# A change to a kernel

A Trainium2 kernel in raw Bass. Each change is traced through the code before it is run; then its result is given, and at the end why.

## The inputs

From the reference program:

~~~python
D_MODEL = 1024
BATCH = 1
SEQ = 2048
DEPTH = 1
DEC_BATCH = 1
DEC_SEQ = 32
PAST_LEN = 2048
CHUNK = 64
POOL_WINDOWS = (2, 4, 8, 16)
N_POOL_GROUPS = 4
POOL_GROUP_DIM = 128
POOL_WIDTH = N_POOL_GROUPS * POOL_GROUP_DIM
POOL_OUT_GROUP = D_MODEL // N_POOL_GROUPS
POOL_BUF = max(POOL_WINDOWS) - 1
N_HEADS = 8
N_KV_HEADS = 2
HEAD_DIM = 64
Q_GROUP = N_HEADS // N_KV_HEADS
ATTN_WIDTH = N_HEADS * HEAD_DIM
KV_WIDTH = N_KV_HEADS * HEAD_DIM
WINDOW = 128
WINDOW_CHUNKS = WINDOW // CHUNK
ROPE_DIM = HEAD_DIM // 4
ROPE_THETA = 500000.0
D_FF = 4 * D_MODEL
RMS_EPS = 1e-6
IN_WIDTH = POOL_WIDTH + ATTN_WIDTH + 2 * KV_WIDTH + 2 * D_MODEL
kernel_name = "hybrid_pool_swa_sink_streaming_step"
_drawn_inputs = setup_inputs
def setup_inputs(seed: int = 0) -> dict:
    key = jax.random.key(seed)
    ks = jax.random.split(key, 20)
    f32 = jnp.float32
    kv_buf = min(WINDOW, PAST_LEN)
    n = lambda k, s, sc: jax.random.normal(k, s, f32) * sc
    return {
        "x_prompt": n(ks[0], (BATCH, SEQ, D_MODEL), 1.0),
        "x_sample": n(ks[1], (DEC_BATCH, DEC_SEQ, D_MODEL), 1.0),
        "cache_k": n(ks[2], (DEPTH, DEC_BATCH, kv_buf, N_KV_HEADS, HEAD_DIM), 1.0),
        "cache_v": n(ks[3], (DEPTH, DEC_BATCH, kv_buf, N_KV_HEADS, HEAD_DIM), 1.0),
        "state_pool": n(ks[4], (DEPTH, DEC_BATCH, POOL_BUF, POOL_WIDTH), 1.0),
        "norm_mix": 1.0 + n(ks[5], (DEPTH, D_MODEL), 0.02),
        "w_in": n(ks[6], (DEPTH, D_MODEL, IN_WIDTH), D_MODEL ** -0.5),
        "sinks": n(ks[7], (DEPTH, N_HEADS), 0.5),
        "w_pool": n(ks[8], (DEPTH, N_POOL_GROUPS, POOL_GROUP_DIM, POOL_OUT_GROUP), POOL_GROUP_DIM ** -0.5),
        "pool_scale": 1.0 + n(ks[9], (DEPTH, D_MODEL), 0.02),
        "w_attn_up": n(ks[10], (DEPTH, ATTN_WIDTH, D_MODEL), ATTN_WIDTH ** -0.5),
        "w_out": n(ks[11], (DEPTH, D_MODEL, D_MODEL), D_MODEL ** -0.5),
        "norm_mlp": 1.0 + n(ks[12], (DEPTH, D_MODEL), 0.02),
        "w_up": n(ks[13], (DEPTH, D_MODEL, D_FF), D_MODEL ** -0.5),
        "w_down": n(ks[14], (DEPTH, D_FF, D_MODEL), D_FF ** -0.5),
        "norm_final": 1.0 + n(ks[15], (D_MODEL,), 0.02),
    }
def setup_inputs(seed=0):
    import zlib
    import numpy as np
    out = dict(_drawn_inputs(seed))
    spreads = {}
    factors = {'sinks': 8.0, 'pool_scale': 6.159, 'norm_mlp': 3.367, 'norm_final': 2.844}
    for name, (base, spread) in spreads.items():
        noise = np.random.default_rng([zlib.crc32(name.encode()), seed]).standard_normal(out[name].shape)
        drawn = base * np.exp(spread * noise) if base else spread * noise
        out[name] = __import__('jax').numpy.asarray(drawn.astype(out[name].dtype))
    for name, factor in factors.items():
        out[name] = (out[name] * factor).astype(out[name].dtype)
    return out
~~~

## The kernel

This version passes the check below. Parts that the changes do not touch are left out, as marked.

~~~python
from contextlib import ExitStack
import numpy as np
import concourse.bass as bass
from concourse import mybir
F32 = mybir.dt.float32
F32R = mybir.dt.float32r
ALU = mybir.AluOpType
ACT = mybir.ActivationFunctionType
AX = mybir.AxisListType.X
P = 128
D = 1024
KD = D // P
SEQ, DEC = 2048, 32
TB = 512
NB = SEQ // TB
# ... lines 16 to 19 left out
NJ = 4
# ... lines 21 to 28 left out
CMAX = TB + DEC
# ... lines 30 to 56 left out
WS = CMAX // 2
SB = NB - 1
QW = 4 * P
PAIRS = 4
# ... lines 61 to 86 left out
def build(nc, x_blocks, x_last, weights, consts, vectors, tables, state_s, kcache_t, vcache, kold, vold,
          y_blocks, y_last, k_new, v_new, p_new, k_old_out, v_old_out, ks_new, vs_new, ps_new):
    with ExitStack() as ctx:
        def sem(name):
            return ctx.enter_context(nc.semaphore(name))
        class Signal:
            def __init__(self, name, items):
                self.sem = sem(name)
                self.count = {item: n + 1 for n, item in enumerate(items)}
        def cols(b):
            return CMAX if b == SB else TB
# ... lines 98 to 100 left out
        def region(size):
            at = top[0]
            top[0] = at + (size + 31) // 32 * 32
            return at
        def place(name, shape, at, dt=F32):
            return nc.alloc_sbuf_tensor_at(name, shape, dt, offset=at)
        def own(name, shape, dt=F32):
            return place(name, shape, region(4 * int(np.prod(shape[1:]))), dt)
        n7_bytes = 7 * PAIRS * HT * 4
        n_bytes = KD * CMAX * 4
        hT = own("hT", [P, KD, CMAX])
        at_x = region(KD * CMAX * 4)
# ... lines 113 to 123 stand in the diff
        columns = own("columns", [P, 7, 4])
        carry, carry_s, state = (own(n, [P, G, 16]) for n in ("carry", "carry_s", "state"))
        assert top[0] <= 229344
        nH, nL = place("nH", [P, KD, CMAX], at_n, F32R), place("nL", [P, KD, CMAX], at_n + n_bytes, F32R)
        n_tail = at_n + 2 * n_bytes
        rope = place("rope", [P, 2, CMAX], n_tail)
        qbuf = place("qbuf", [P, NJ * CMAX], n_tail + 8 * CMAX)
        pr = place("pr", [P, 2, 4 * P], n_tail + 24 * CMAX)
        prT = place("prT", [P, 2, 4 * P], n_tail + 24 * CMAX + 4096)
        n7H, n7L = (place(f"n7{x}", [P, 7, PAIRS, HT], at_n + i * n7_bytes, F32R) for i, x in enumerate("HL"))
        midH, midL = place("midH", [P, KD, CMAX], at_m, F32R), place("midL", [P, KD, CMAX], at_m + n_bytes, F32R)
        m_tail = at_m + 2 * n_bytes
        attH, attL = (place(f"att{x}", [P, NJ, CMAX], m_tail + i * 16 * CMAX, F32R) for i, x in enumerate("HL"))
        vA = place("vA", [P, NT, P], m_tail + 32 * CMAX)
        vS = place("vS", [KEYS_S, P], m_tail + 32 * CMAX + 2048)
        kcT = place("kcT", [P, CH], m_tail + 32 * CMAX + 2560)
        m7H, m7L = (place(f"m7{x}", [P, 7, PAIRS, HT], at_m + i * n7_bytes, F32R) for i, x in enumerate("HL"))
        last_bytes = 7 * PAIRS * WS * 4
# ... lines 142 to 144 left out
        nlH, nlL = (place(f"nl{x}", [P, 7, PAIRS, WS], at_n_last + i * last_bytes, F32R) for i, x in enumerate("HL"))
        mlH, mlL = (place(f"ml{x}", [P, 7, PAIRS, WS], at_m_last + i * last_bytes, F32R) for i, x in enumerate("HL"))
        half_bytes = RING * QW * 4
        wring = place("wring", [P, RING, 2, QW], at_w, F32R)
        wm = [place(f"wm{h}", [P, 2, 2, WIDTH], at_w + h * half_bytes, F32R) for h in range(2)]
        xbs = [place(f"xb{h}", [P, 3, XWMAX], at_w + h * half_bytes) for h in range(2)]
        diffs = [place(f"diff{h}", [P, XWMAX], at_w + h * half_bytes + 12 * XWMAX) for h in range(2)]
# ... lines 152 to 157 stand in the diff
        fsq = place("fsq", [P, 4, WS], at_z)
        wsum = [place("wsum0", [P, 4, QW], m_tail), place("wsum1", [P, 4, QW], n_tail + 8 * CMAX)]
        wsplit = [place("wsplit0", [P, 3, 2, QW], m_tail + 4 * QW * 4, F32R),
                  place("wsplit1", [P, 3, 2, QW], at_w + half_bytes, F32R)]
# ... lines 162 to 175 left out
        auxA = ctx.enter_context(nc.psum_tensor("auxA", [P, 2, 512], F32))
        auxB = ctx.enter_context(nc.psum_tensor("auxB", [P, 2, 512], F32))
        def pview(t, b):
            return t[:, 0:2, 0:WS] if b == SB else t[:, 0:1, 0:TB]
        def sview(ap, b):
            return ap[:, 0:cols(b)].rearrange("p (s n) -> p s n", s=2 if b == SB else 1)
        def f(ap):
            return ap.bitcast(F32)
        def wide(b):
            return WS if b == SB else HT
# ... lines 186 to 193 left out
        def z(b, j, lo, hi, step=1):
            return (zl if b == SB else zt)[:, j % 2, lo:hi:step, :]
# ... lines 196 to 204 left out
        y_out = [sem(f"y_out{i}") for i in range(KD // 2)]
# ... lines 206 to 216 left out
        blocks = range(NB)
        later = range(1, NB)
        norms = [("x", 0)]
        for b in blocks:
            norms += [("h", b)] + ([("x", b + 1)] if b + 1 < NB else []) + [("f", b)]
        def tile_at(kind, b, k):
            if kind == "x" or (kind, b) == ("h", 0):
                return k
            return ORD[k] if kind == "h" or b == 0 else FK[k]
# ... lines 226 to 231 stand in the diff
        s_nH = Signal("gained_high", [(*n, k) for n in plain for k in range(KD)])
        s_nL = Signal("gained_low", [(*n, k) for n in plain for k in range(KD)])
        s_rc, s_fc = sem("inverse_copied"), sem("half_inverse_copied")
        s_fl, s_fly = sem("last_tiles_gained"), sem("last_tiles_normed")
        s_tab = Signal("angles_scaled", [(b,) for b in blocks])
        s_y = Signal("y_normed", [(b, k) for b in blocks for k in range(KD)])
# ... lines 238 to 292 left out
        s_fsum, s_froot, s_fr = (Signal(f"half_{n}", [(0,), (1,)]) for n in ("squares_summed", "root_taken", "root_inverted"))
        s_fg = Signal("half_gained", [(GAINED_AT[k],) for k in sorted(GAINED_AT)])
        s_fy = Signal("first_half_normed", [(GAINED_AT[k],) for k in sorted(GAINED_AT)])
        def wait(eng, signal, *item):
            eng.wait_ge(signal.sem, signal.count[item])
# ... lines 298 to 354 left out
        def inverse(kind):
            return acc if kind == "f" else rms
        def squares_bank(kind, b):
            return (kind, b) not in (("x", 0), ("h", 0))
        def squares(kind, b, k):
            if (kind, b) == ("x", 0):
                return sview(hT[:, k, :], b)
            if (kind, b) == ("f", 0) and k > 0:
                return prod[k % 2][:, 1:2, :]
            if squares_bank(kind, b):
                return sview(acc, b) if k == 0 else pview(auxA, b) if b == SB else auxA[:, 1:2, :]
            return sview(sq[:, k % 2, :], b)
        def half(ap, side):
# ... lines 368 to 373 stand in the diff
            return half(acc, side) if m == 0 else fsq[:, square_place(side, m), :]
        block = ctx.enter_context(nc.Block())
        @block.sync
        def _(sp):
            def raw_place_free(*item):
                for before in raw_free[item]:
                    wait_split_low(sp, *before)
                    if before[0] == "plain":
                        wait(sp, s_S, before[2] // 2)
            def load_mixer_unit(b, i):
                raw_place_free("mix", b, i)
                w, slot = unit_width(i), raw_at["mix", b, i]
                sp.dma_start(raw[:, slot // 2, 0:w], weights[unit_row(b, i), :, 0:w]).then_inc(raw_in[slot], 16)
            def load_plain_unit(n):
                raw_place_free("plain", 0, n)
                slot = raw_at["plain", 0, n]
                sp.dma_start(raw[:, slot // 2, :], weights[plain_row(n), :, :]).then_inc(raw_in[slot], 16)
            def load_raw_token(b, t):
# ... lines 392 to 394 left out
                if r in (1, 2, 4):
                    tile, lo = (j + PAIRS, QW) if r == 4 else (j, (r - 1) * QW)
                    src = weights[mlp_row(ph // 2, ph % 2, tile), :, lo:lo + QW]
                else:
                    src = sums_d[ph * PAIRS + j, :, SUM[r], :]
                sp.dma_start(rawq[:, slot, :], src).then_inc(raw_in[slot], 16)
            def load_split_token(b, t):
                ph, (j, r) = t // NT7, pair_product(b, t)
                if t < 4:
                    wait(sp, s_pL, b, G - 1)
                else:
                    wait_product(sp, b, M_MLP - 2 + (t - 4) // 2)
                at = SPLIT_PHASES.index(ph) * PAIRS + j
                slot = ring_slot(b, t)
                sp.dma_start(f(wring[:, slot, :, :]), split_d[at, :, SUM[r], :, :]).then_inc(ring_in[slot], 16)
            def load_rope(b):
                if b > 0:
                    wait(sp, s_q, b - 1, NJ)
                sp.dma_start(rope[:, :, 0:cols(b)], tables[:, :, b * TB:b * TB + cols(b)]).then_inc(rope_in, 16)
            sp.dma_start(vec[:, :], vectors).then_inc(vec_in, 16)
            load_mixer_unit(0, 0)
            for k in range(KD):
                sp.dma_start(xT[:, k, 0:TB], x_blocks[0, :, k, :]).then_inc(x_first[k], 16)
            load_mixer_unit(0, 1)
            sp.dma_start(cst[:, :], consts).then_inc(const_in, 16)
# ... lines 420 to 422 left out
            sp.dma_start(state[:, :, :], state_s).then_inc(sample_in, 16)
            sp.dma_start(k_old_out, kold).then_inc(copy_out, 16)
            sp.dma_start(v_old_out, vold).then_inc(copy_out, 16)
# ... lines 426 to 429 left out
            for n in range(2 * KD * NQ):
                load_plain_unit(n)
                if n == 3:
                    wait(sp, s_h, 0, KD - 1)
                    sp.dma_start(xT[:, :, 0:TB], x_blocks[1, :, :, :]).then_inc(x_in, 16)
            for b in later:
                for i in range(RAW if b > 1 else 0, M_MLP):
                    load_mixer_unit(b, i)
                    if (b, i) == (SB, RAW):
                        wait_token(sp, b - 1, TOKENS - 1)
                        sp.dma_start(kcT[:, :], kcache_t).then_inc(sample_in, 16)
                        sp.dma_start(vS[DEC:KEYS_S, :], vcache).then_inc(sample_in, 16)
                if b == 1:
                    for s in range(2):
                        sp.wait_ge(set_out[s], set_count[PHASES * PAIRS - 2 + s])
                ahead = 0
                for t in range(-RING, TOKENS):
                    for r in raw_tokens(b, ahead, t + 14):
                        if b < SB and r >= TOKENS - NT7 + 21:
                            wait_token(sp, b, TOKENS - NT7 + 8)
# ... lines 450 to 453 left out
                    if b + 1 < NB and 0 <= t < NT7 and t % 3 == 2 and t // 3 < KD:
                        k = t // 3
                        if k == 0:
                            wait(sp, s_h, b, KD - 1)
                        src = x_last[:, k, :] if b + 1 == SB else x_blocks[b + 1, :, k, :]
                        sp.dma_start(xT[:, k, 0:cols(b + 1)], src).then_inc(x_in, 16)
                    if b + 1 < NB and t == TOKENS - NT7 + 13:
                        wait_token(sp, b, TOKENS - NT7 - 1)
                        load_rope(b + 1)
                    if b + 1 < NB and t in (TOKENS - 16, TOKENS - 12, TOKENS - 8, TOKENS - 4):
                        load_mixer_unit(b + 1, (t - TOKENS + 16) // 4)
            sp.wait_ge(copy_out, 32)
            for part in (0, 2, 1, 3):
# ... lines 467 to 472 stand in the diff
        def _(pe):
            def stream(out, b, lhs, rhs, first, last):
                for s, lo, hi in ((0, 0, WS), (1, WS, CMAX)) if b == SB else ((0, 0, TB),):
                    ins = nc.tensor.matmul(out[:, s, 0:hi - lo], lhs, rhs[:, lo:hi], start=first, stop=last)
                return ins
            def three(out, b, wslot, off, high, low, k, first, last):
                wh, wl = wslot[:, 0, off:off + P], wslot[:, 1, off:off + P]
                stream(out, b, wh, high[:, k, :], first, False)
                stream(out, b, wh, low[:, k, :], False, False)
                return stream(out, b, wl, high[:, k, :], False, last)
            def product(b, i, high, low, nk, before_k=None):
                wslot = wm[HALF[b]][:, i % 2]
                for k in range(nk):
                    if before_k:
                        before_k(k)
                    ins = three(prod[i % 2], b, wslot, k * P, high, low, k, k == 0, k == nk - 1)
# ... lines 489 to 502 left out
            def mixer_product(b, i):
                kind, m = PLAN[b][i]
                wait_split_low(pe, "mix", b, i)
                high, low, nk = {"ao": (attH, attL, NJ), "out": (midH, midL, KD)}.get(kind, (nH, nL, KD))
# ... lines 507 to 515 left out
                def before(k):
                    if i == 0:
                        wait(pe, s_nL, "x", b, k)
                    if i == M_OUT:
                        wait(pe, s_mL, b, k)
# ... lines 521 to 546 stand in the diff
                    wait(pe, s_root, "f", b - 1)
                else:
                    wait(pe, s_root, "x", b)
                    pe.wait_ge(const_in, 16)
                for t in range(NT):
                    ins = nc.tensor.transpose(auxA[:, 1, t * P:(t + 1) * P], work[:, 1, t * P:(t + 1) * P], ident)
                if b == SB:
                    ins = nc.tensor.transpose(auxA[0:DEC, 0, 0:P], work[:, 1, TB:CMAX], ident)
                ins.then_inc(s_vt.sem, 1)
            def scores(b, c):
# ... lines 557 to 563 left out
                for g in range(KV):
                    rows, bank = slice(g * HD, (g + 1) * HD), auxA[:, g, :]
# ... lines 566 to 647 left out
            def token(b, ph, k, kps):
# ... lines 649 to 682 left out
                high, low = m7(b) if down else n7(b)
                for kp in kps:
# ... lines 685 to 689 left out
                    xh, xl = high[:, QUAD[r], kp, :], low[:, QUAD[r], kp, :]
# ... lines 691 to 695 left out
            def phase(b, ph):
                every = (0, 1, 2, 3)
                if ph % 2:
                    for kps in ((0, 1), (2,), (3,)):
                        for k in range(6):
                            token(b, ph, k, kps)
# ... lines 702 to 708 stand in the diff
                        token(b, ph, k, (3,))
                else:
                    for k in range(6):
                        token(b, ph, k, every)
                    if ph == 2 and b + 1 < NB:
                        sum_squares("x", b + 1)
# ... lines 715 to 731 left out
        def _(act):
            def copy(out, in_, scale=1.0):
                return nc.scalar.activation(out, in_, ACT.Copy, scale=scale)
            def split_high(b, i):
                wait_raw(act, "mix", b, i)
                w = unit_width(i)
                copy(wm[HALF[b]][:, i % 2, 0, 0:w], raw[:, raw_at["mix", b, i] // 2, 0:w]).then_inc(w_high, 1)
            def split_high_plain(n):
                wait_raw(act, "plain", 0, n)
                copy(wm[0][:, n % 2, 0, :], raw[:, raw_at["plain", 0, n] // 2, :]).then_inc(w_high, 1)
            def split_high_token(b, t):
                wait_raw(act, "tok", b, t)
                copy(wring[:, ring_slot(b, t), 0, :], rawq[:, raw_at["tok", b, t], :]).then_inc(w_high, 1)
            def square(kind, b, k, src):
                at = norms.index((kind, b))
                if squares_bank(kind, b):
                    if k == 0:
                        wait(act, s_sum, *norms[at - 1])
                    if (kind, b, k) == ("f", 0, 0):
                        act.wait_ge(s_rc, 1)
                    if k >= 3 and (kind, b) == ("f", 0):
                        wait(act, s_acc, kind, b, k - 2)
                    elif k >= 2 and (kind, b) != ("f", 0):
                        wait(act, s_acc, kind, b, k - 1)
                elif at and k >= 2:
                    wait(act, s_acc, kind, b, max(1, k - 2))
                elif at:
# ... lines 759 to 764 stand in the diff
                nc.scalar.activation(sview(to, b), pview(auxA, b), ACT.Sqrt, bias=eps,
                                     scale=1.0 / D).then_inc(s_root.sem, 1)
            def gained_high(kind, b, k):
                src, gain = (xT, g_mix) if kind == "x" else (hT, g_mlp)
                copy(nH[:, k, 0:cols(b)], src[:, k, 0:cols(b)], gain[:, k:k + 1]).then_inc(s_nH.sem, 1)
            def exps(b, c):
                wait(act, s_negm, b, c)
                n, w = (KV, KEYS_S) if c == NC else (4, P)
                for i in range(n):
                    at = i % (n // KV) * w
                    nc.scalar.activation(pr[:, c % 2, i * w:(i + 1) * w], auxA[:, i * KV // n, at:at + w], ACT.Exp,
                                         bias=negm[:, i:i + 1], scale=SCALE, accum_out=rsum[:, i:i + 1])
                nc.scalar.activation(esink[:, 0:n], sinkd[:, 0:n], ACT.Exp).then_inc(s_exp.sem, 1)
            def copy_probs(b, c):
                wait(act, s_pt, b, c)
                if c == NC:
                    copy(prT[0:KEYS_S, 0, 0:2 * P], auxB[0:KEYS_S, 1, 0:2 * P]).then_inc(s_ptS.sem, 1)
                else:
                    copy(prT[:, c % 2, :], auxB[:, 1, :]).then_inc(s_ptS.sem, 1)
            def attn_high(b, c):
                wait(act, s_pv, b, c)
                w = DEC if c == NC else CH
                copy(attH[:, :, c * CH:c * CH + w],
                     auxB[:, 0, 0:NJ * w].rearrange("p (j n) -> p j n", j=NJ)).then_inc(s_aH.sem, 1)
            def merged_high(b, m):
                wait(act, s_mrg, b, m)
                copy(midH[:, m, 0:cols(b)], hT[:, m, 0:cols(b)], 0.5).then_inc(s_mH.sem, 1)
            def pooled_high(b, g):
                wait(act, s_p, b, g)
                diff = diffs[1 - HALF[b]]
                ins = copy(midH[:, POOLED + g, 0:TB], diff[:, 16:XW])
# ... lines 796 to 798 left out
            def store_y(b, part):
                wait(act, s_y, b, 2 * part + 1)
                ks = slice(2 * part, 2 * part + 2)
                dst = y_last[:, ks, :] if b == SB else y_blocks[b, :, ks, :]
                act.dma_start(dst, hT[:, ks, 0:cols(b)]).then_inc(y_out[part], 16)
            def gain_pair(b, m):
# ... lines 805 to 810 left out
                copy(to, halves(hT[:, m, 0:cols(b)]), g_mlp[:, m:m + 1]).then_inc(s_g.sem, 1)
            def gain_pair_high(b, m):
                j = m % PAIRS
                if m < PAIRS:
                    wait(act, s_gT1, b, j)
                    copy(n7(b)[0][:, 0:2, j, :], z(b, j, 1, 3)).then_inc(s_gH2.sem, 1)
                else:
                    wait(act, s_gT4, b, j)
                    copy(n7(b)[0][:, 2:7, j, :], z(b, j, 3, 8)).then_inc(s_gH5.sem, 1)
            def step(b, i):
# ... lines 821 to 830 left out
                if kind == "qkv" and m <= NJ:
                    if m >= 2:
                        wait(act, s_q, b, m - 2)
                    copy(sview(work[:, m % 2, :], b), pview(prod[i % 2], b)).then_inc(s_tmp.sem, 1)
# ... lines 835 to 869 left out
                if i == 6:
# ... lines 871 to 875 left out
                    copy(vA[:, :, :], auxA[:, 1, :].rearrange("p (t f) -> p t f", t=NT)).then_inc(s_vA.sem, 1)
# ... lines 877 to 896 left out
            def sums_high(p):
                st, split = p % 2, p // PAIRS in SPLIT_PHASES
                wait(act, s_S, p)
                if split:
                    copy(wsplit[st][:, :, 0, :], wsum[st][:, 0:3, :]).then_inc(s_SH.sem, 1)
# ... lines 902 to 930 left out
            def plain_down(q):
                for i in range(KD):
# ... lines 933 to 941 left out
                    if q == NQ - 1:
                        gained_high("x", 1, i)
                        if i == 0:
                            act.wait_ge(relu_done, hid(q, KD - 1))
                            wait(act, s_tab, 1)
                            copy(rms[:, 0:TB], acc[:, 0:TB]).then_inc(s_rc, 1)
# ... lines 948 to 955 left out
            def copy_p1(b, q, j):
# ... lines 957 to 962 left out
                copy(z(b, j, 1, 2), bank_a(b, j).unsqueeze(1)).then_inc(s_z1.sem, 1)
            def copy_p5(b, q, j):
                copy(z(b, j, 3, 4), bank_c(b, j).unsqueeze(1)).then_inc(s_z2.sem, 1)
            def copy_u2(b, q, j):
                copy(z(b, j, 0, 1), bank_a(b, j).unsqueeze(1)).then_inc(s_z0.sem, 1)
# ... lines 968 to 976 left out
            def high5(b, q, j):
                wait(act, s_T2, b, q, j)
                copy(m7(b)[0][:, 0:5, j, :], z(b, j, 1, 6)).then_inc(s_H5.sem, 1)
            def high2(b, q, j):
                wait(act, s_T4, b, q, j)
                copy(m7(b)[0][:, 5:7, j, :], z(b, j, 6, 8)).then_inc(s_H2.sem, 1)
# ... lines 983 to 987 left out
            def up_step(b, q, k):
# ... lines 989 to 1005 left out
                    copy_p5(b, q, 3)
                if k == 20:
                    copy_u2(b, q, 2)
# ... lines 1009 to 1014 stand in the diff
                    square_z01(b, q, 0)
                if k == 11:
                    square_z2(b, q, 0)
# ... lines 1018 to 1044 left out
            def square_half(side, m):
                j = m % PAIRS
                if m == 0:
                    wait(act, s_sum, "h", SB)
# ... lines 1049 to 1060 left out
                nc.scalar.activation(half_square(side, m), half(hT[:, m, :], side), ACT.Square).then_inc(s_fs.sem, 1)
            def gain_half(m):
                copy(half(hT[:, m, :], 0), half(hT[:, m, :], 0), g_fin[:, m:m + 1]).then_inc(s_fg.sem, 1)
            def root_half(side):
                act.wait_ge(s_fsum.sem, s_fsum.count[side,])
# ... lines 1066 to 1071 left out
            def down_step(b, q, k):
                weights_ahead(b, (2 * q + 1) * NT7 + k)
                if q == 0 and b + 1 < NB and k % 3 == 2 and k // 3 < KD:
# ... lines 1075 to 1079 left out
                if b + 1 < NB:
# ... lines 1081 to 1101 left out
                act.wait_ge(x_first[k], 16)
                gained_high("x", 0, k)
            split_high(0, 1)
            for k in range(KD):
# ... lines 1106 to 1111 stand in the diff
                    root("h", 0)
                    sums_high(0)
                    for q in range(NQ):
                        plain_up(q)
# ... lines 1116 to 1122 left out
                        wait_token(act, b, (2 * q + 1) * NT7 + k)
                        down_step(b, q, k)
            for m in LATE_TILES:
                copy(half(hT[:, m, :], 1), half(hT[:, m, :], 1), g_fin[:, m:m + 1]).then_inc(s_fl, 1)
# ... lines 1127 to 1133 stand in the diff
                act.wait_ge(y_out[part], 16 * NB + (32 if part == 2 else 16))
            act.wait_ge(kv_out, 64)
            act.wait_ge(pool_out, 32)
        @block.vector
        def _(dve):
            tt, stt = nc.vector.tensor_tensor, nc.vector.scalar_tensor_tensor
            chain = [0]
            def link(ins):
                chain[0] += 1
                ins.then_inc(vec_chain, 1)
                dve.wait_ge(vec_chain, chain[0])
            def low(out, x, high):
                return tt(out, x, f(high), ALU.subtract)
            def split_low(b, i):
                w, wslot = unit_width(i), wm[HALF[b]]
                dve.wait_ge(w_high, split_no["mix", b, i])
                low(wslot[:, i % 2, 1, 0:w], raw[:, raw_at["mix", b, i] // 2, 0:w], wslot[:, i % 2, 0, 0:w]).then_inc(w_low, 1)
            def split_low_plain(n):
                dve.wait_ge(w_high, split_no["plain", 0, n])
                low(wm[0][:, n % 2, 1, :], raw[:, raw_at["plain", 0, n] // 2, :], wm[0][:, n % 2, 0, :]).then_inc(w_low, 1)
            def split_low_token(b, t):
                dve.wait_ge(w_high, split_no["tok", b, t])
                slot = wring[:, ring_slot(b, t)]
                low(slot[:, 1, :], rawq[:, raw_at["tok", b, t], :], slot[:, 0, :]).then_inc(w_low, 1)
            def add_square(kind, b, k):
                wait(dve, s_sq, kind, b, k)
                total = sview(acc, b)
                if k == 1:
                    tt(total, squares(kind, b, 0), squares(kind, b, 1), ALU.add).then_inc(s_acc.sem, 1)
# ... lines 1163 to 1168 stand in the diff
                nc.vector.reciprocal(r, r).then_inc(s_r.sem, 1)
            def invert_part(kind, b, part):
                w = cols(b) // NT
                r = inverse(kind)[:, part * w:(part + 1) * w]
                wait(dve, s_root, kind, b)
# ... lines 1174 to 1176 left out
            def gained_low(kind, b, k):
                src, gain = (xT, g_mix) if kind == "x" else (hT, g_mlp)
                wait(dve, s_nH, kind, b, k)
                n = cols(b)
                stt(out=nL[:, k, 0:n], in0=src[:, k, 0:n], scalar=gain[:, k:k + 1], in1=f(nH[:, k, 0:n]),
                    op0=ALU.mult, op1=ALU.subtract).then_inc(s_nL.sem, 1)
            def scale_angles(b):
                dve.wait_ge(rope_in, 16 * (b + 1))
                wait(dve, s_r, "x", b)
                table = rope[:, :, 0:cols(b)]
                tt(table, table, (acc if b == 1 else rms)[:, 0:cols(b)].unsqueeze(1).to_broadcast([P, 2, cols(b)]),
                   ALU.mult).then_inc(s_tab.sem, 1)
            def final(b, k):
                stt(out=hT[:, k, 0:cols(b)], in0=hT[:, k, 0:cols(b)], scalar=g_fin[:, k:k + 1],
                    in1=acc[:, 0:cols(b)], op0=ALU.mult, op1=ALU.mult).then_inc(s_y.sem, 1)
            def rotate(b, i):
                n = cols(b)
# ... lines 1194 to 1268 left out
            def gain_pair(b, m):
                j, pos = m % PAIRS, ORD.index(m)
                wait(dve, s_g, b, m)
                if m < PAIRS:
# ... lines 1273 to 1279 left out
                    low(n7(b)[1][:, 0:2, j, :], z(b, j, 1, 3), n7(b)[0][:, 0:2, j, :]).then_inc(s_gL2.sem, 1)
# ... lines 1281 to 1295 left out
                low(n7(b)[1][:, 2:7, j, :], z(b, j, 3, 8), n7(b)[0][:, 2:7, j, :]).then_inc(s_gL5.sem, 1)
            def step(b, i):
# ... lines 1298 to 1302 left out
                if i == NJ + 1:
# ... lines 1304 to 1306 left out
                    tt(sview(v, b), pview(prod[i % 2], b), sview(rms, b), ALU.mult).then_inc(s_vn.sem, 1)
                if kind == "xp":
                    xp_out(b, m)
                if kind == "gp":
                    if b > 0:
                        dve.wait_ge(y_out[m // 2], 16 * b)
# ... lines 1313 to 1317 left out
                if kind == "out":
                    tt(sview(hT[:, m, :], b), sview(xT[:, m, :], b), pview(prod[i % 2], b), ALU.add).then_inc(s_h.sem, 1)
# ... lines 1320 to 1361 left out
            def sums_low(n):
                p = n // 2
                if n % 2 == 0 and p // PAIRS in SPLIT_PHASES:
                    wait(dve, s_SH, p)
                    low(wsplit[p % 2][:, :, 1, :], wsum[p % 2][:, 0:3, :], wsplit[p % 2][:, :, 0, :]).then_inc(s_SL.sem, 1)
# ... lines 1367 to 1371 left out
            def plain_up(q):
                for i in range(KD):
# ... lines 1374 to 1384 left out
                    low(midL[:, m, 0:TB], y, midH[:, m, 0:TB]).then_inc(hid_low, 1)
                    sums_low(n)
            def plain_down(q):
                for i in range(KD):
                    m, n = ORD[i], 16 * q + KD + i
                    wait_plain(dve, n)
                    tt(sview(hT[:, m, :], 0), sview(hT[:, m, :], 0), pview(prod[i % 2], 0), ALU.add).then_inc(down_added, 1)
# ... lines 1392 to 1408 left out
            def relu_z01(b, q, j):
                wait(dve, s_t1, b, q, j)
                stt(out=z(b, j, 0, 2), in0=z(b, j, 0, 2), scalar=0.0, in1=halves(rms[:, 0:cols(b)]), op0=ALU.max,
# ... lines 1412 to 1415 left out
            def relu_z2(b, q, j):
                wait(dve, s_t2, b, q, j)
                stt(out=z(b, j, 3, 4), in0=z(b, j, 3, 4), scalar=0.0, in1=rms[:, 0:wide(b)].unsqueeze(1), op0=ALU.max,
                    op1=ALU.mult).then_inc(s_y2.sem, 1)
            def relu_z3(b, q, j):
                stt(out=z(b, j, 6, 7), in0=bank_a(b, j).unsqueeze(1), scalar=0.0, in1=rms[:, wide(b):cols(b)].unsqueeze(1), op0=ALU.max,
# ... lines 1422 to 1434 left out
            def low5(b, q, j):
                wait(dve, s_H5, b, q, j)
                low(m7(b)[1][:, 0:5, j, :], z(b, j, 1, 6), m7(b)[0][:, 0:5, j, :]).then_inc(s_L5.sem, 1)
            def low2(b, q, j):
                wait(dve, s_H2, b, q, j)
                low(m7(b)[1][:, 5:7, j, :], z(b, j, 6, 8), m7(b)[0][:, 5:7, j, :]).then_inc(s_L2.sem, 1)
            def weights_ahead(b, t):
# ... lines 1442 to 1447 stand in the diff
                    return
                if k == 7:
                    if q == 0:
                        wait(dve, s_r, "h", b)
# ... lines 1452 to 1513 left out
            def add_half_squares(side, m):
# ... lines 1515 to 1522 left out
                tt(total, total, half_square(side, m), ALU.add).then_inc(s_fa.sem, 1)
# ... lines 1524 to 1558 left out
            def down_step(b, q, k):
# ... lines 1560 to 1566 left out
                if q == 0 and b + 1 < NB and k % 3 == 0 and 1 < k // 3 <= KD:
# ... lines 1568 to 1570 left out
                if b + 1 < NB:
# ... lines 1572 to 1579 left out
                if b == SB:
                    for side, m in ADDED_AT.get(k, []):
                        add_half_squares(side, m)
                    if k == 23:
                        invert_first(0, WS // 2)
                    if k == 24:
                        invert_first(WS // 2, WS)
# ... lines 1587 to 1591 left out
            for k in range(KD):
                gained_low("x", 0, k)
            split_low(0, 1)
            for k in range(KD):
# ... lines 1596 to 1601 stand in the diff
                    invert("h", 0)
                    for q in range(NQ):
                        plain_up(q)
                        plain_down(q)
# ... lines 1606 to 1614 left out
            nc.vector.reciprocal(half(acc, 1), half(acc, 1)).then_inc(s_fr.sem, 1)
            dve.wait_ge(s_fr.sem, s_fr.count[1,])
            for k in range(KD - len(LATE_TILES)):
                if k == 1:
                    dve.wait_ge(s_fc, 1)
                right = half(hT[:, k, :], 1)
                stt(out=right, in0=right, scalar=g_fin[:, k:k + 1], in1=auxA[:, 0, 0:WS] if k else half(acc, 1),
                    op0=ALU.mult, op1=ALU.mult).then_inc(s_y.sem, 1)
        @block.gpsimd
        def _(pool):
            tt = nc.gpsimd.tensor_tensor
            def link(ins):
                chain[0] += 1
                ins.then_inc(pool_chain, 1)
                pool.wait_ge(pool_chain, chain[0])
            def sum_weights(p):
# ... lines 1631 to 1636 left out
                a11, a12 = raw[:, first, 0:QW], raw[:, first, QW:2 * QW]
                a21, a22 = raw[:, second, 0:QW], raw[:, second, QW:2 * QW]
                link(tt(s[:, 2, :], a11, a21, ALU.subtract))
                link(tt(s[:, 1, :], s[:, 2, :], a22, ALU.subtract))
# ... lines 1641 to 1647 stand in the diff
            pool.wait_ge(start, 1)
            pool.wait_ge(const_in, 16)
            for b in blocks:
                if b == SB:
# ... lines 1652 to 1654 left out
                for g in range(G):
# ... lines 1656 to 1659 left out
                    link(nc.gpsimd.tensor_copy(x[:, 0:16], carry[:, g, :]) if b > 0 else nc.gpsimd.memset(x[:, 0:16], 0.0))
                    if b == SB:
                        link(nc.gpsimd.tensor_copy(x[:, XW:XW + 16], state[:, g, :]))
                        link(nc.gpsimd.tensor_copy(carry_s[:, g, :], x[:, XWMAX - 16:XWMAX]))
                    nc.gpsimd.tensor_copy(carry[:, g, :], x[:, XW - 16:XW]).then_inc(s_carry.sem, 1)
                    src = x
                    for s in range(g + 1):
                        lo, dst = 2 ** (s + 1) - 1, sq[:, s % 2, :]
                        link(tt(dst[:, lo:w], src[:, lo:w], src[:, lo - 2 ** s:w - 2 ** s], ALU.add))
                        src = dst
                    link(nc.gpsimd.tensor_scalar(diff[:, 16:w], src[:, 16:w], 1.0 / 2 ** (g + 1), None, ALU.mult))
                    if b == 0:
                        link(tt(diff[:, 16:32], src[:, 16:32], head_scale[:, g, :], ALU.mult))
# ... lines 1673 to 1675 left out
                    if b == SB:
                        ins = tt(midL[:, POOLED + g, TB:CMAX], diff[:, XWMAX - DEC:XWMAX], f(midH[:, POOLED + g, TB:CMAX]), ALU.subtract)
# ... lines 1678 to 1683 left out
            for k in sorted(GAINED_AT):
# ... lines 1685 to 1687 left out
                tt(left, left, half(acc, 0), ALU.mult).then_inc(s_fy.sem, 1)
            pool.wait_ge(s_fl, len(LATE_TILES))
            pool.wait_ge(s_fr.sem, s_fr.count[1,])
            for m in LATE_TILES:
                right = half(hT[:, m, :], 1)
                tt(right, right, half(acc, 1), ALU.mult).then_inc(s_fly, 1)
# ... lines 1694 to 1708 left out
def unit_layout(w_in, w_pool, w_attn_up, w_out, w_up, w_down):
# ... lines 1710 to 1712 left out
    def cols(at):
        return np.arange(at, at + P)
# ... lines 1715 to 1730 left out
    for kind, m in MIXER:
# ... lines 1732 to 1784 left out
~~~

## The check

Each version is built for the chip and then run in the instruction-level simulator with its race detector on. The run must end, and the outputs must be finite and agree with the reference within bounds. A version can fail by a data race, a semaphore race, a deadlock, NaN or inf, wrong values, a read of memory that it has not written, or a refusal by the build. The simulator fills memory that was never written with NaN and refuses most reads of bytes that still belong to an earlier tile. The race detector takes semaphore waits and drains, with what follows from them, as order. Queue order serves between TensorE's matmuls and transposes, except in the row-tile case below; on another engine it does not order a compute instruction's write after an earlier compute instruction's read, whatever the distance. It also counts as data races, when nothing orders them, two engines on one PSUM bank and 32-partition quadrant, reads included; two matmuls from different row tiles of one tiling mode into one bank and quadrant; and two Pool instructions in which different Q7 cores both read or both write the same 16 partitions, the cores being counted from each operand's start partition. A wait on an engine's compute instruction covers its earlier compute instructions. Most reads of SBUF or PSUM bytes last written under another tensor's name are refused, padding included.

## Change 1, to the kernel above

~~~diff
--- before.py
+++ after.py
@@ -113,11 +113,14 @@
         xT = place("xT", [P, KD, CMAX], at_x)
         at_m, at_n = region(2 * n7_bytes), region(2 * n7_bytes)
         at_w, at_r, at_z = region(RING * 2 * QW * 4), region(RAW * WIDTH * 4), region(2 * 8 * WS * 4)
-        rms, acc = own("rms", [P, CMAX]), own("acc", [P, CMAX])
+        at_rms, at_acc = region(4 * CMAX), region(4 * CMAX)
+        rms, acc = place("rms", [P, CMAX], at_rms), place("acc", [P, CMAX], at_acc)
+        h_total_high = place("h_total_high", [P, CMAX], at_rms, F32R)
+        total_low = place("total_low", [P, CMAX], at_acc, F32R)
         kT = own("kT", [P, 2 * K_HALF + DEC])
         vB = own("vB", [P, NT + 1, P])
         cst = own("cst", [P, P + G * 16])
-        ones = own("ones", [P, P])
+        ones_r = own("ones_r", [P, P], F32R)
         vec = own("vec", [P, 4 * KD + 6])
         nsink = own("nsink", [P, 6])
         eps_tile = own("eps", [P, 1])
@@ -152,6 +155,7 @@
         raw = place("raw", [P, RAW, WIDTH], at_r)
         rawq = place("rawq", [P, 2 * RAW, QW], at_r)
         work = place("work", [P, 3, CMAX], at_z)
+        f_total_high = place("f_total_high", [P, CMAX], at_z + 8 * CMAX, F32R)
         sq = place("sq", [P, 2, XWMAX], at_z + 12 * CMAX)
         zt = place("zt", [P, 2, 8, HT], at_z)
         zl = place("zl", [P, 2, 8, WS], at_z)
@@ -226,6 +230,8 @@
         s_sq = Signal("squared", [(*n, k) for n in norms for k in range(KD)])
         s_acc = Signal("squares_added", [(*n, k) for n in norms for k in range(1, KD)])
         s_sum = Signal("squares_summed", norms)
+        split_totals = [(kind, b) for kind, b in norms if (kind, b) in [("h", 1), ("h", 2), ("h", 3), ("f", 0), ("f", 1), ("f", 2)]]
+        s_th, s_tl = Signal("total_high", split_totals), Signal("total_low", split_totals)
         s_root = Signal("root_taken", norms)
         s_r = Signal("root_inverted", norms)
         plain = [("x", 0), ("h", 0)] + [("x", b) for b in later]
@@ -368,6 +374,8 @@
             return ap[:, side * WS:(side + 1) * WS]
         def square_place(side, m):
             return (squared.index((side, m)) - 3) % 4
+        def total_high(kind):
+            return h_total_high if kind == "h" else f_total_high
         def half_square(side, m):
             if (side, m) in ((1, 3), (1, 6)):
                 return auxA[:, 0, 0:WS]
@@ -467,6 +475,8 @@
                 wait(sp, s_fy, 2 * part + 1)
                 ks = slice(2 * part, 2 * part + 2)
                 sp.dma_start(y_last[:, ks, 0:WS], hT[:, ks, 0:WS]).then_inc(y_out[part], 16)
+            wait(sp, s_y, NB - 1, 3)
+            sp.dma_start(y_last[:, 2:4, WS:CMAX], hT[:, 2:4, WS:CMAX]).then_inc(y_out[1], 16)
             sp.wait_ge(s_fly, len(LATE_TILES))
             sp.dma_start(y_last[:, KD - 2:KD, WS:CMAX], hT[:, KD - 2:KD, WS:CMAX]).then_inc(y_out[KD // 2 - 1], 16)
         @block.tensor
@@ -521,26 +531,30 @@
                     if (b, i, k) == (0, 2, 0):
                         sum_squares("x", 0)
                     if b > 0 and (i, k) == (1, 0):
-                        sum_squares("f", b - 1)
+                        sum_split_squares("f", b - 1)
                 product(b, i, high, low, nk, before)
+            def sum_split_squares(kind, b):
+                wait(pe, s_tl, kind, b)
+                if kind == "f":
+                    wait(pe, s_root, "x", b + 1)
+                stream(auxA, b, ones_r[:, :], total_high(kind), True, False)
+                stream(auxA, b, ones_r[:, :], total_low, False, True).then_inc(s_sum.sem, 1)
             def sum_squares(kind, b):
                 wait(pe, s_acc, kind, b, KD - 1)
                 if (kind, b) == ("x", 0):
                     pe.wait_ge(start, 1)
-                if kind == "f" and b + 1 < NB:
-                    wait(pe, s_root, "x", b + 1)
                 if kind == "x" and b > 1:
                     wait(pe, s_root, "h", b - 1)
-                stream(auxA, b, ones[:, :], acc, True, True).then_inc(s_sum.sem, 1)
+                stream(auxA, b, f(ones_r[:, :]), acc, True, True).then_inc(s_sum.sem, 1)
             def sum_first_half():
                 wait(pe, s_root, "h", SB)
                 pe.wait_ge(s_fa.sem, s_fa.count[0, 7])
-                nc.tensor.matmul(auxA[:, 0, 0:WS], ones[:, :], acc[:, 0:WS], start=True, stop=True).then_inc(s_fsum.sem, 1)
+                nc.tensor.matmul(auxA[:, 0, 0:WS], f(ones_r[:, :]), acc[:, 0:WS], start=True, stop=True).then_inc(s_fsum.sem, 1)
             def sum_second_half():
                 wait(pe, s_fa, 1, 6)
-                nc.tensor.matmul(auxA[:, 1, 0:WS], ones[:, :], acc[:, WS:CMAX], start=True, stop=False)
+                nc.tensor.matmul(auxA[:, 1, 0:WS], f(ones_r[:, :]), acc[:, WS:CMAX], start=True, stop=False)
                 wait(pe, s_fs, 1, 7)
-                nc.tensor.matmul(auxA[:, 1, 0:WS], ones[:, :], half_square(1, 7), start=False, stop=True).then_inc(s_fsum.sem, 1)
+                nc.tensor.matmul(auxA[:, 1, 0:WS], f(ones_r[:, :]), half_square(1, 7), start=False, stop=True).then_inc(s_fsum.sem, 1)
             def transpose_v(b):
                 wait(pe, s_vn, b)
                 if b > 0:
@@ -702,7 +716,7 @@
                 elif ph == 0:
                     for k in range(4):
                         token(b, ph, k, every)
-                    sum_squares("h", b)
+                    sum_split_squares("h", b)
                     for k in (4, 5):
                         token(b, ph, k, (0, 1, 2))
                     for k in (4, 5):
@@ -759,6 +773,9 @@
                     wait(act, s_acc, *norms[at - 1], KD - 1)
                 nc.scalar.activation(squares(kind, b, k), sview(src[:, tile_at(kind, b, k), :], b),
                                      ACT.Square).then_inc(s_sq.sem, 1)
+            def split_total_high(kind, b):
+                wait(act, s_acc, kind, b, KD - 1)
+                copy(total_high(kind)[:, 0:cols(b)], acc[:, 0:cols(b)]).then_inc(s_th.sem, 1)
             def root(kind, b):
                 wait(act, s_sum, kind, b)
                 to = acc if (kind, b) == ("x", 1) else inverse(kind)
@@ -1009,6 +1026,8 @@
                 if k == 22:
                     copy_u2(b, q, 3)
                 weights_ahead(b, 2 * q * NT7 + k)
+                if q == 0 and k == 1:
+                    split_total_high("h", b)
                 if q == 0 and k == 3:
                     root("h", b)
                 if k == 9:
@@ -1106,6 +1125,8 @@
                 square("x", 0, k, xT)
             act.wait_ge(start, 1)
             for b in blocks:
+                if b > 0:
+                    split_total_high("f", b - 1)
                 for i in range(M_MLP):
                     step(b, i)
                 if b == 0:
@@ -1127,7 +1148,7 @@
             root_half(1)
             act.wait_ge(s_fr.sem, s_fr.count[1,])
             copy(auxA[:, 0, 0:WS], half(acc, 1)).then_inc(s_fc, 1)
-            for lo, hi in ((0, 2), (2, 4), (4, 5), (5, 6)):
+            for lo, hi in ((0, 2), (4, 5), (5, 6)):
                 wait(act, s_y, NB - 1, hi - 1)
                 act.dma_start(y_last[:, lo:hi, WS:CMAX], hT[:, lo:hi, WS:CMAX]).then_inc(y_out[lo // 2], 16)
             for part in range(KD // 2):
@@ -1163,6 +1184,9 @@
                 elif k > 1:
                     wait(dve, s_acc, kind, b, k - 1)
                     tt(total, total, squares(kind, b, k), ALU.add).then_inc(s_acc.sem, 1)
+            def split_total_low(kind, b):
+                wait(dve, s_th, kind, b)
+                low(total_low[:, 0:cols(b)], acc[:, 0:cols(b)], total_high(kind)[:, 0:cols(b)]).then_inc(s_tl.sem, 1)
             def invert(kind, b):
                 r = (acc if (kind, b) == ("x", 1) else inverse(kind))[:, 0:cols(b)]
                 wait(dve, s_root, kind, b)
@@ -1442,6 +1466,8 @@
                 for n in raw_tokens(b, max(RING, t + RING - 1), t + RING):
                     split_low_token(b, n)
             def up_step(b, q, k):
+                if q == 0 and k == 2:
+                    split_total_low("h", b)
                 if q == 0 and k == 3:
                     weights_ahead(b, k)
                     invert("h", b)
@@ -1596,6 +1622,8 @@
                 add_square("x", 0, k)
             nc.vector.tensor_scalar(nsink[:, :], vec[:, 4 * KD:4 * KD + 6], -1.0, None, ALU.mult)
             for b in blocks:
+                if b > 0:
+                    split_total_low("f", b - 1)
                 for i in range(M_MLP):
                     step(b, i)
                 if b == 0:
@@ -1641,7 +1669,7 @@
                 tt(s[:, 0, :], s[:, 1, :], a11, ALU.subtract)
                 tt(s[:, 3, :], a12, s[:, 1, :], ALU.add).then_inc(s_S.sem, 1)
             chain = [0]
-            link(nc.gpsimd.memset(ones[:, :], 1.0))
+            link(nc.gpsimd.memset(ones_r[:, :], 1.0))
             link(nc.gpsimd.memset(eps, EPS))
             link(nc.gpsimd.memset(k_before, 0.0))
             nc.gpsimd.memset(vB[CH:P, 0, :], 0.0).then_inc(start, 1)
~~~

### Trace

1. The diff, hunk by hunk.
- Layout: `rms` and `acc` get explicit offsets. `h_total_high` shares the bytes of `rms`, `total_low` those of `acc`, and `ones` becomes `ones_r` in F32R.
- `f_total_high` sits at `at_z + 8 * CMAX`, the bytes of `work[:, 2, :]`.
- New signals `s_th` and `s_tl` run over `split_totals`; a helper `total_high` is added.
- SP: a second-half store of `y_last` tiles 2 and 3 is added, on `y_out[1]`.
- PE: `sum_split_squares` serves f(b-1) and h(b) for b > 0; the other sums use `f(ones_r)`.
- ACT: `split_total_high` is added at up_step k == 1 and at the block top; the (2, 4) store is removed.
- DVE: `split_total_low` is added at up_step k == 2 and at the block top.
- Pool: the memset targets `ones_r`.

2. Space. `region` rounds to 32 bytes. 4 * 544 = 2176 is a multiple of 32, so the two regions equal the two old `own` calls. `ones_r` is 512 bytes, as before. `f_total_high` ends at 12 * CMAX = 6528 bytes into `at_z`, whose size is 2 * 8 * 272 * 4 = 17408. The top does not move.

3. Signal order. `norms` is x0, h0, x1, f0, h1, x2, f1, h2, x3, f2, h3, f3. The filter leaves f0, h1, f1, h2, f2, h3, with counts 1 to 6. ACT emits f0 at the top of block 1, h1 in its up_step with q == 0, f1 at the top of block 2, and finally h3 in block 3. DVE emits in the same order. Each semaphore has one incrementing engine, so counts and items agree.

4. Is the in-place split on `acc` ordered? ACT waits `s_acc[kind, b, 7]`, copies `acc` to the high tensor and increments `s_th`. DVE waits `s_th`, then `low(total_low, acc, total_high)` reads `acc` under its own name and overwrites the same bytes as `total_low`. ACT's read is finished by then, and source and destination coincide exactly. DVE's own last write of `acc` comes before `s_acc`, so it is covered through ACT. PE waits `s_tl` and reads both tensors under the names that last wrote them.

5. Is `acc` later read under its old name without a write? After h(b), the next norm's k == 0 square writes `acc`, after ACT's `wait(act, s_sum, *norms[at - 1])`. After h3, `square_half` at m == 0 waits `s_sum` for h SB and writes through `half(acc, side)`. After f(b-1), `root` waits `s_sum` and writes `acc`. All of these follow PE's reads, so both name and order hold.

6. Does `h_total_high` destroy a live `rms`? The old `root("h", b)` overwrote `rms` slightly later. The new write waits `s_acc[h, b, 7]`, a DVE increment that covers earlier DVE reads, such as the v scaling and `scale_angles`. `root` rewrites `rms` after `s_sum`, which follows PE's read and, through `s_tl`, DVE's read. The relu operations see `rms` only after that. The f split cannot use these bytes, because the inverse for x(b) is live there; the separate address respects that.

7. PSUM. For h1, squares with k ≥ 1 lie in `auxA[:, 1:2, :]`, and for SB in both banks. The sum starts after `s_tl`, which follows `s_acc` 7, so DVE has finished reading them. The high stream opens with start=True and the low stream adds with start=False. For SB the order is bank 0 high, bank 1 high, bank 0 low, bank 1 low; each `first_mm` clears only its own 2 KiB bank, as the Trainium skill's PSUM page states. The two groups do not damage each other. For f, the wait on `s_root[x, b + 1]` stays, so ACT has finished that root's read of `auxA`.

8. Numbers and operands. The high part is rounded to F32R by ACT's write and the residual by DVE's, and 1.0 survives rounding. High plus low keeps the sum well inside normal accuracy. Both matmul operands are F32R in the split sums and both F32 in the others. Widths are 512 or 272. The Pool memset of an F32R tensor writes SBUF; the Trainium skill does not say whether that dtype is refused. The `start` semaphore still follows it in a linked chain.

9. Deadlock for h. ACT at k == 1 waits for the last h addition. Are all h squares and additions issued before these points? They formerly only had to come before PE's sum after token 3. The lines that place them are left out. DVE's k == 2 waits for ACT's k == 1, and PE tokens 0 to 3 precede the sum. No printed wait closes a cycle.

10. Deadlock for f. At the block top ACT waits `s_acc[f, b-1, 7]`. The last square must be issued by the end of `down_step` or `plain_down`, not in step 0 of the next block. Those lines are left out too. PE's sum was already due at (i, k) = (1, 0), which allows either placement.

11. `f_total_high` against older data. For b = 2 and 3 its bytes overlap `zt`. The last z reads are the `high2` and `low2` of q = 3; `low2` follows `s_H2`, and the final hT additions and the additions of the squares follow it on DVE. ACT's wait on `s_acc` 7 covers them. The Pool scratch `sq` starts at 12 * CMAX, exactly where the new tensor ends.

12. `f_total_high` against new data. ACT's qkv copies write `work[:, m % 2, :]`, slots 0 and 1 only, and `transpose_v` reads slot 1. Slot 2 belongs to users in omitted lines, perhaps `rotate`. If `rotate(b, 0)` writes slot 2 after product 0 without waiting for `s_sum[f, b-1]`, it would race with PE's read before product 1. The printed lines show neither that write nor its waits, so this stays the main exposure.

13. Stores. SP now waits `s_y[3, 3]` and stores columns 272 to 543 of tiles 2 and 3. ACT keeps tiles 0 and 1, 4, and 5; SP has 6 and 7. `y_out[1]` receives the same number of increments, so ACT's last wait at 16 * NB + 16 is still met. DVE's `s_y` depends on nothing later on SP, and the left half is a disjoint store.

14. Weighing. Every printed hand-over is closed by a wait. The riskiest access is PE's read of `f_total_high` over `work[:, 2, :]`: its writers are covered by `wait(pe, s_tl, kind, b)`, while the next writer of the slot is unseen. If a fault exists, a data race there is the most likely, then a deadlock at the block top, then a build refusal of the F32R memset. The forecast is a pass, with moderate confidence.

Verdict before the run: it passes the check (chance of passing: 60 in 100).

### Result

The version was refused by the build.

~~~text
AssertionError: memset: ap has dtype dt.float32r, which MEMSET cannot write (the compiler back end fails NEFF generation with NCC_IXCG864, an ISA check); memset a float32 bitcast of the access pattern instead, ap.bitcast(dt.float32), which fills it with the constant's float32 bits (a float32r matmul truncates the low 12 mantissa bits of whatever the tile holds)
  line 1802, in kernel: build(nc, *args)
  line 1651, in build: @block.gpsimd
  line 1672, in _: link(nc.gpsimd.memset(ones_r[:, :], 1.0))
~~~

## Trying a fix

The build stops at Pool's `link(nc.gpsimd.memset(ones_r[:, :], 1.0))`, line 1672 of the message: MEMSET cannot write an access pattern of dtype float32r. The change turned `ones`, an F32 tensor, into `ones_r` with F32R and passed the new tensor to the same memset unchanged. Step 8 left this refusal open and step 14 ranked it third; no semaphore or address takes part. A repair can write the float32 bits of 1.0 into the same tensor while its name stays F32R for both split matmuls. The printed helper `f` gives that bitcast. Making the tensor F32 again would only move the casts to the split matmuls. The other printed memsets show no F32R target: `eps`, `k_before`, `vB` and `carry`'s staging tile `x` are F32.

~~~diff
--- before.py
+++ after.py
@@ -1670,5 +1670,5 @@
                 tt(s[:, 3, :], a12, s[:, 1, :], ALU.add).then_inc(s_S.sem, 1)
             chain = [0]
-            link(nc.gpsimd.memset(ones_r[:, :], 1.0))
+            link(nc.gpsimd.memset(f(ones_r[:, :]), 1.0))
             link(nc.gpsimd.memset(eps, EPS))
             link(nc.gpsimd.memset(k_before, 0.0))
~~~

The memset now sees F32, and the bits of 1.0 have zeros in the 12 low mantissa bits, so the F32R matmuls read exact ones. Size, tensor name, chain count and `start` stay as they were. The refusal ended the build before any run, so it may hide the race on `work[:, 2, :]` from step 12 or a deadlock at the block top. The printed waits close all else, so a pass is more likely. Chance of passing: 73 in 100.

The patched version passed the check.

The run confirms that the float32 bitcast removes the refusal and that nothing it hid fails the check; the patched version was not run on a chip. The patch cures the fault for the check and gives up no part of the change or overlap. That the staging tile `x` is F32 was a guess at its left-out definition. "The printed waits close all else" claims too much: steps 9, 10 and 12 rest on left-out lines.

## Why change 1 failed

The deciding rule comes from the message: a memset takes a float32 bitcast of an F32R access pattern, never the pattern itself. It is applied while `build` traces `@block.gpsimd`, before any simulation.

Before the change, the same memset wrote the F32 tensor `ones`, so its output dtype was legal. The sums then read that tensor as it was, with no bitcast.

On a chip. The build refuses this version, so no program exists and nothing reaches a chip.

The trace in hindsight. Step 8 met the faulty line but left the question open. It did not compare the line with the rest of the change, which wraps the F32 uses on PE as `f(ones_r[:, :])` but leaves the memset bare. It is the only printed memset whose output became F32R.

Step 14 forecast a pass, which was wrong, and ranked the refusal third, behind a race and a deadlock, although a refusal is met before either. It should have carried more weight than two suspicions resting on omitted lines. Step 12's possible race on `work[:, 2, :]` and the deadlock doubts of steps 9 and 10 are not faults that the check found: the patched version keeps those lines and passes. The space sums of step 2 and the six counts of step 3 stand.

To carry over. When a buffer has the F32R dtype, new or changed, check every instruction that writes it, the memset included: MEMSET cannot write the F32R pattern itself, and the message's cure is the float32 bitcast. Settle an open question of legality before weighing run-time suspicions, because the build meets it first.
